# A change to a kernel

A Trainium2 kernel in raw Bass. Each change is traced through the code before it is run; then its result is given, and at the end why.

## The inputs

From the reference program:

~~~python
D_MODEL = 1024
BATCH = 1
SEQ = 512
DEPTH = 1
HEAD_DIM = 64
DIFF_HEADS = 8
DIFF_VDIM = 2 * HEAD_DIM
NSA_HEADS = 16
NSA_GROUPS = 4
NSA_HPG = NSA_HEADS // NSA_GROUPS
CMP_BLOCK = 32
CMP_STRIDE = 16
CMP_HIDDEN = 256
SEL_BLOCK = 64
SEL_TOP = 16
WINDOW = 512
FORCED_SCORE = 1e4
D_FF = 4 * D_MODEL
ROPE_THETA = 10000.0
EPS = 1e-6
Q_BLOCK = 128
DIFF_QK = DIFF_HEADS * 2 * HEAD_DIM
DIFF_V = DIFF_HEADS * DIFF_VDIM
NSA_Q = NSA_HEADS * HEAD_DIM
NSA_KV = NSA_GROUPS * HEAD_DIM
NSA_GATE = NSA_HEADS * 3
MERGE_GATE = 2 * D_MODEL
COLUMN_SPLITS = (DIFF_QK, DIFF_QK, DIFF_V, NSA_Q, NSA_KV, NSA_KV, NSA_KV, NSA_KV, NSA_KV, NSA_KV, NSA_GATE, MERGE_GATE)
D_IN = DIFF_QK * 2 + DIFF_V + NSA_Q + 6 * NSA_KV + NSA_GATE + MERGE_GATE
DEPTH_2 = 2
N_HEADS_A = D_MODEL // HEAD_DIM
WIDTH_A = N_HEADS_A * HEAD_DIM
N_Q_HEADS_B = D_MODEL // HEAD_DIM
N_KV_HEADS_B = 4
GROUP_B = N_Q_HEADS_B // N_KV_HEADS_B
WIDTH_B = N_Q_HEADS_B * HEAD_DIM
WINDOW_2 = 128
def setup_inputs(seed=0):
    out = dict(first_inputs(seed))
    for name, value in second_inputs(seed + 1).items():
        if name != "x":
            out[name + "_2"] = value
    return out
def setup_inputs(seed=0):
    import zlib
    import numpy as np
    out = dict(_drawn_inputs(seed))
    spreads = {}
    factors = {'ln_mix_g': 3.172,
     'diff_q_norm_g': 5.131,
     'diff_k_norm_g': 6.444,
     'diff_lambda_q1': 8.0,
     'diff_lambda_k2': 3.293,
     'diff_subln_g': 5.649,
     'nsa_q_norm_g': 8.0,
     'nsa_k_norm_g': 8.0,
     'cmp_pos_k': 8.0,
     'cmp_pos_v': 3.539,
     'ln_mlp_g': 3.121,
     'norm_a_g_2': 8.0,
     'b_forget_2': 8.0,
     'qnorm_a_g_2': 8.0,
     'knorm_a_g_2': 8.0,
     'kv_norm_g_2': 8.0,
     'knorm_b_g_2': 8.0,
     'norm_b_g_2': 8.0,
     'qnorm_b_g_2': 8.0,
     'sinks_2': 55.136}
    for name, (base, spread) in spreads.items():
        noise = np.random.default_rng([zlib.crc32(name.encode()), seed]).standard_normal(out[name].shape)
        drawn = base * np.exp(spread * noise) if base else spread * noise
        out[name] = __import__('jax').numpy.asarray(drawn.astype(out[name].dtype))
    for name, factor in factors.items():
        out[name] = (out[name] * factor).astype(out[name].dtype)
    return out
~~~

## The kernel

This version passes the check below. Parts that the changes do not touch are left out, as marked.

~~~python
from contextlib import ExitStack
import concourse.bass as bass
import numpy as np
from concourse import mybir
F32 = mybir.dt.float32
F32R = mybir.dt.float32r
BF16 = mybir.dt.bfloat16
I32 = mybir.dt.int32
ALU = mybir.AluOpType
ACT = mybir.ActivationFunctionType
AX = mybir.AxisListType
P = 128
# ... lines 13 to 33 left out
N_FORGET, N_ANGLE = 18, 10
# ... lines 35 to 40 left out
def plan():
    runs = {}
    runs["diff_in"] = (
        [(f"dq{i}", "w_in", DQ + W * i, 0, 2, "tok", "ht", ("norm", W * i, 8, "dq")) for i in range(2)]
        + [(f"dk{i}", "w_in", DK + W * i, 0, 2, "tok", "ht", ("norm", 1024 + W * i, 8, "dk")) for i in range(2)]
        + [(f"dv{i}", "w_in", DV + W * i, 0, 2, "tok", "ht", ("plain", 2048 + W * i)) for i in range(2)]
        + [(f"mg0{i}", "w_in", MG + W * i, 0, 2, "col", "ht", ("act", "Sigmoid", "mx", i)) for i in range(2)])
    runs["nsa_in"] = (
        [(f"pd{i}", "w_proj_diff", W * i, 0, 2, "col", "ys", ("gate_mul", i)) for i in range(2)]
        + [("kc", "w_in", KC, 0, 2, "tok", "ht", ("plain", 1024))]
        + [(f"nq{i}", "w_in", NQ + W * i, 0, 2, "tok", "ht", ("norm", W * i, 8, "nq")) for i in range(2)]
        + [("ks", "w_in", KS, 0, 2, "tok", "ht", ("norm", 1536, 4, "ks")),
           ("kw", "w_in", KW, 0, 2, "tok", "ht", ("norm", 2048, 4, "kw")),
# ... lines 54 to 63 left out
    runs["fox_in"] = (
        [("fq0", "w_in_a_2", FQ, 0, 2, "tok", "ht", ("norm", 0, 8, "fq")),
         ("fg", "w_in_a_2", FG, 0, 0, "narrow", "ht", ("narrow", 16)),
         ("fq1", "w_in_a_2", FQ + W, 0, 2, "tok", "ht", ("norm", W, 8, "fq"))]
        + [(f"fk{i}", "w_in_a_2", FK + W * i, 0, 2, "tok", "ht", ("norm", 1024 + W * i, 8, "fk")) for i in range(2)]
# ... lines 69 to 71 left out
    runs["swa_in"] = (
        [("skv", "w_kv_2", 0, 0, 2, "tok", "ht", ("norm", 1024, 4, "sk"))]
        + [(f"sq{i}", "w_in_b_2", W * i, 0, 2, "tok", "ht", ("norm", W * i, 8, "sq")) for i in range(2)])
# ... lines 75 to 77 left out
    for name, groups in runs.items():
        out[name] = []
        for n, w, c, r, units, kind, src, then in groups:
# ... lines 81 to 83 left out
            rotated = then[0] == "norm" and then[3] not in ("fq", "fk")
# ... lines 85 to 94 left out
            normed += then[0] == "norm"
# ... lines 96 to 98 left out
class Unit:
# ... lines 100 to 105 left out
    def first(self):
        return isinstance(self.n, int) and self.n < 2
class Attention:
    def __init__(self, name, units, stage=0, banded=False, lead=0, run=None):
# ... lines 110 to 112 left out
        self.lead, self.run, self.steps = lead, run, NT * units
# ... lines 114 to 152 left out
FOX = Attention("fox", 8, lead=1, run="fox_side")
SWA = Attention("swa", 8, banded=True, lead=2, run="swa_side")
def program(nc, I, out):
    RUNS = plan()
    LAST = {a: [g for r in RUNS.values() for g in r if g["by"] == a][-1]["freed"] for a in ("act", "dve")}
    with ExitStack() as ctx:
        KB = 1024
        at = {"ht": 0, "raw": 32, "spl": 48, "qkv": 80, "mx": 128, "y": 144, "sc": 160}
        arena = ctx.enter_context(nc.sbuf_tensor("arena", [P, 188 * KB // 4], F32))
        base = nc.sbuf_base - 188 * KB
        def region(name, where, shape, dt=F32, plus=0):
            return nc.alloc_sbuf_tensor_at(name, [P, *shape], dt, offset=base + at[where] * KB + plus)
# ... lines 165 to 237 left out
        CUMD = nc.dram_tensor("decay_sums", [1, 16 * 3 * S], BF16).ap()
# ... lines 239 to 256 left out
        f_link, f_tr, cum_out, fox_ck0, fox_ck1 = [sem(x) for x in (
            "f_link", "f_tr", "cum_out", "fox_ck0", "fox_ck1")]
# ... lines 259 to 290 left out
        NARROW_2 = [g for g in RUNS["fox_in"] if g["kind"] == "narrow"][0]
# ... lines 292 to 295 left out
        FORGET_BANK = 4 * (RUNS["fox_in"][5]["group"] % 2)
        MEAN_BANK = 4 * (RUNS["nsa_in"][0]["group"] % 2)
        SUB_BANK = 4 - MEAN_BANK
        NEXT_GROUP = [RUNS[r][0]["group"] for r in ("diff_in", "mlp", "fox_in", "swa_in")]
        SIDE = {a.name: RUNS[a.run][0] for a in (FOX, SWA)}
# ... lines 301 to 337 left out
        def _(sp):
            def weights(groups, skip=0, only=None):
                units = [(g, u) for g in groups for u in range(g["units"])][skip:][:only]
# ... lines 341 to 368 left out
            def stage_units(a, pieces):
# ... lines 370 to 375 left out
                def v(m):
                    if not m.first():
# ... lines 378 to 423 left out
            narrow_weights(NARROW_2, used=1)
# ... lines 425 to 430 left out
            weights(RUNS["fox_in"], only=4)
            sp.wait_ge(freed["dve"], RUNS["mlp"][-1]["freed"])
            sp.dma_start(XD, X[:].rearrange("p t n -> p (t n)")).then_inc(x_parked, 16)
            weights(RUNS["fox_in"], skip=4)
            sp.wait_ge(f_link, N_FORGET + 5)
# ... lines 436 to 466 left out
        def _(act):
# ... lines 468 to 487 left out
            def split_hi(n, hold=()):
# ... lines 489 to 491 left out
                for w in hold:
# ... lines 493 to 508 left out
            def evict(g):
# ... lines 510 to 516 left out
                        act.activation(R2[:, b], PS[:, b0 + b], ACT.Relu)\
                           .then_inc(u_relu if b < 3 else freed["act"], 1)
                    for b in range(4):
                        act.wait_ge(u_sq, 4 * g["relus"] + b + 1)
                        act.activation(UU[:, HI, k0 + b], R2[:, b], ACT.Copy).then_inc(u_hi, 1)
                    return
                if then[0] == "mix":
                    for k in range(4 * then[1], 4 * then[1] + 4):
                        act.wait_ge(g_add, k + 1)
                        act.activation(HT[:, HI, k], GG[:, k], ACT.Copy).then_inc(g_hi, 1)
                if g["by"] != "act":
                    return
                if then[0] == "narrow":
                    n = then[1]
                    act.wait_ge(nw_used, 1 if n == 48 else 3)
                    act.activation(NCM[0:n], PS[0:n, b0], ACT.Copy).then_inc(nw_cm, 1)
                    if n == 48:
                        narrow_out(g)
                    return
                act.wait_ge(unit_used, g["unit"] + g["units"])
                if then[0] in ("norm", "plain"):
                    for t in range(NT):
                        last = act.activation(QKV[:, t, then[1]:then[1] + W], PS[:, b0 + t], ACT.Copy)
                    last.then_inc(freed["act"], 1)
                elif then[0] == "act":
                    for b in range(4):
                        last = act.activation(ACC[then[2]][:, 4 * then[3] + b], PS[:, b0 + b],
                                              ACT.Sigmoid if then[1] == "Sigmoid" else ACT.Silu)
                    last.then_inc(freed["act"], 1)
            def narrow_out(g):
                n = g["then"][1]
                src = PS[:, 4 * (g["group"] % 2) + 3].rearrange("p (t n) -> p t n", n=P)[:, :, 0:n]
                act.wait_ge(nw_used, 2 if n == 48 else 4)
                act.activation(GT[:] if n == 48 else FL[:, 0], src, ACT.Sigmoid if n == 48 else ACT.Copy)\
                   .then_inc(freed["act"], 1)
            def root(g):
                if g["then"][0] == "norm":
# ... lines 554 to 560 stand in the diff
                if not primed:
                    for n in (start, start + 1):
                        split_hi(n, hold)
                if first:
                    first()
                for k, g in enumerate(groups):
                    if k in at:
                        at[k]()
                    if k:
                        evict(groups[k - 1])
                        root(groups[k - 1])
# ... lines 572 to 577 stand in the diff
                            act.activation(XN[:, t, 0:W], X[:, t, 0:W], ACT.Square, accum_out=XS[:, 0, t:t + 1])
                if norm:
                    norm_x(norm, groups[-1])
                else:
                    evict(groups[-1])
                    root(groups[-1])
            def norm_x(k, g):
                for t in range(NT):
                    if k == 0:
                        act.wait_ge(x_in[t // 2], 16)
                        act.activation(XN[:, t], X[:, t], ACT.Square, accum_out=XS[:, 1, t:t + 1]).then_inc(x_sq, 1)
                        act.wait_ge(x_sq, t + 1)
                    else:
                        act.wait_ge(*((x_res, (NT - 1) * (k - 1) + t + 1) if t < NT - 1 else (freed["dve"], g["freed"])))
                        act.activation(XN[:, t, W:D], X[:, t, W:D], ACT.Square, accum_out=XS[:, 3, t:t + 1])\
                           .then_inc(x_sq, 1)
                        act.wait_ge(x_ms, NT * (k - 1) + t + 1)
                    act.activation(XS[:, 2, t:t + 1], XS[:, 1, t:t + 1], ACT.Sqrt, bias=EPSC[:], scale=1.0 / D)\
                       .then_inc(x_rt, 1)
                if k == 0:
                    act.wait_ge(ln_in, 16 * 5 + 2)
                for kt in range(KT):
                    act.wait_ge(x_tr, KT * k + kt + 1)
                    act.activation(HT[:, HI, kt], PS[:, bank_of(k, kt)], ACT.Copy,
                                   scale=1.0 if k == 3 else LNG[:, k, kt:kt + 1]).then_inc(x_hi, 1)
            def attend(a):
                s = A[a.name]
                def exps(m, t):
                    idx = NT - 1 - t
                    if idx == 0 and not m.first():
                        act.wait_ge(s["pt_tr"], 4 * (m.n - 1))
                    w = a.width(t) + a.sink
                    for h in range(2):
                        act.wait_ge(s["mx"], 8 * m.n + 2 * idx + h + 1)
                        p = PB[:, m.slot, h, a.offset(t):a.offset(t) + w]
                        last = act.activation(p, PS[:, 2 * (idx % 2) + h, 0:w], ACT.Exp, bias=NM[:, m.slot, h, t:t + 1],
                                              accum_out=LS[:, m.slot, h, t:t + 1])
# ... lines 615 to 623 left out
                def high_qk(m, i):
                    act.wait_ge(s["tk" if i else "tq"], m.n + 1)
                    if i == 0 and not m.first():
# ... lines 627 to 728 left out
            def narrow_hi(i, n):
                act.wait_ge(nw_full, 16 * (i + 1))
                act.wait_ge(nw_zero, i + 1)
                for half in range(2):
                    act.activation(narrow_split(HI, half, n), NW[:, 4 * half:4 * half + 4, 0:n], ACT.Copy)\
                       .then_inc(nw_hi, 1)
# ... lines 735 to 749 left out
                for k in range(KT):
                    act.wait_ge(y_t, k + 1)
                    act.activation(YS[:, HI, k], Y[:, k], ACT.Copy).then_inc(y_hi, 1)
            def hidden(i):
                act.wait_ge(c_hid, i + 1)
                if i:
                    act.wait_ge(c_out, 1)
                act.activation(HID[:].rearrange("p m n -> p (m n)"), PS[:, c_bank(7 if i else 5) + 2 * i, 0:248],
                               ACT.Gelu_apprx_tanh).then_inc(c_gelu, 1)
            def key_root():
                act.wait_ge(c_link, 5)
                act.activation(CS[0:124, 2:3], CS[0:124, 1:2], ACT.Sqrt).then_inc(c_root, 1)
            def compressed():
                hidden(1)
                act.wait_ge(c_tr, 3)
                act.wait_ge(consts, 11)
                for h in range(2):
                    r = slice(HD * h, HD * h + HD)
                    last = act.activation(KBD[r, :, h, 0:N_CMP],
                                          PS[r, 7, 0:124].rearrange("p (g n) -> p g n", n=N_CMP), ACT.Copy)
                last.then_inc(c_kb, 1)
                act.wait_ge(c_out, 2)
                for h in range(2):
                    last = act.activation(KDC[0:124, h], PS[0:124, 6, 0:HD], ACT.Copy)
                last.then_inc(c_kb, 1)
            def compressed_branch():
                act.wait_ge(c_vb, 1)
                for k in range(KT):
                    act.wait_ge(q_tr, k + 1)
                    act.activation(QC[:, k], PS[:, k], ACT.Copy).then_inc(q_kept, 1)
                for g in range(GROUPS):
                    act.wait_ge(q_link, STEP["less", g])
                    act.activation(CP[:, g], CP[:, g], ACT.Exp).then_inc(q_e, 1)
                for g in range(GROUPS):
                    act.wait_ge(q_pt, g + 1)
                    act.activation(PC[:, g], PS[:, 4 + g], ACT.Copy).then_inc(q_pc, 1)
                for k in range(KT):
                    act.wait_ge(q_o, k + 1)
                    act.activation(Y[:, k], PS[:, k % 4], ACT.Copy).then_inc(q_y, 1)
            def forget():
                narrow_out(NARROW_2)
                act.wait_ge(f_link, 2)
                act.activation(FL[:, 3], FL[:, 2], ACT.Exp, scale=-1.0).then_inc(small_act, 1)
            def lambdas():
                act.wait_ge(lam_d, 2)
                act.activation(LAM[:, 2:4], LAM[:, 0:2], ACT.Exp).then_inc(small_act, 1)
            act.wait_ge(consts, 10)
            norm_x(0, None)
            run(RUNS["diff_in"], at={1: lambdas})
            attend(DIFF)
            sub_norm()
            run(RUNS["nsa_in"], primed=True, at={3: lambda: narrow_hi(0, 48), 5: lambda: hidden(0), 7: key_root})
            compressed()
            compressed_branch()
# ... lines 804 to 810 stand in the diff
                act.activation(ANG[:, 2], ANG[:, 0], ACT.Sin)
                act.activation(ANG[:, 3], ANG[:, 1], ACT.Sin).then_inc(small_act, 1)
            run(RUNS["fox_out"], primed=True, follow=True, at={1: sines}, norm=3)
            run(RUNS["swa_in"], primed=True, follow=True)
            attend_beside(SWA)
            run(RUNS["swa_out"], primed=True)
        @block.vector
        def _(dve):
            def side_lo(n, part):
                dve.wait_ge(hi_done, 8 * n + 4 * part + 4)
                if n not in SIDE_UNITS:
                    dve.tensor_tensor(SPL[:, n % 2, LO, 2 * part:2 * part + 2], RAW[:, n % 2, 2 * part:2 * part + 2],
                                      SPL[:, n % 2, HI, 2 * part:2 * part + 2].bitcast(F32), ALU.subtract)\
                       .then_inc(lo_done, 1)
                    return
                raw, hi, dst = wide(RAW[:, n % 2]), wide(SPL[:, n % 2, HI]), wide(SPL[:, n % 2, LO])
                if n in LN_OF_UNIT:
                    for kt in range(4 * part, 4 * part + 4):
                        last = dve.scalar_tensor_tensor(dst[:, kt], raw[:, kt], LNG[:, LN_OF_UNIT[n], kt:kt + 1],
                                                        hi[:, kt].bitcast(F32), ALU.mult, ALU.subtract)
                else:
                    r = slice(4 * part, 4 * part + 4)
                    last = dve.tensor_tensor(dst[:, r], raw[:, r], hi[:, r].bitcast(F32), ALU.subtract)
                last.then_inc(lo_done, 1)
            def eighth_lo(n, k):
                dve.wait_ge(hi_done, 8 * n + k + 1)
                gain = LNG[:, LN_OF_UNIT[n], k:k + 1] if n in LN_OF_UNIT and n in SIDE_UNITS else 1.0
                last = dve.scalar_tensor_tensor(wide(SPL[:, n % 2, LO])[:, k], wide(RAW[:, n % 2])[:, k], gain,
                                                wide(SPL[:, n % 2, HI])[:, k].bitcast(F32), ALU.mult, ALU.subtract)
                if k % 4 == 3:
                    last.then_inc(lo_done, 1)
            def split_lo(n):
                if n in SIDE_UNITS:
                    side_lo(n, 0)
                    side_lo(n, 1)
                    return
                if n in LN_OF_UNIT:
# ... lines 848 to 880 left out
            def norm_one(g):
                if g["then"][0] != "norm":
# ... lines 883 to 904 left out
            def norm_two(g):
                if g["then"][0] != "norm":
# ... lines 907 to 924 left out
            def evict(g):
                then, b0 = g["then"], 4 * (g["group"] % 2)
                if then[0] == "relu2":
                    k0, n = 4 * then[1], 4 * g["relus"]
                    for b in range(4):
                        if b < 3:
                            dve.wait_ge(u_relu, 3 * g["relus"] + b + 1)
                        else:
                            dve.wait_ge(freed["act"], g["freed"])
                        dve.tensor_tensor(R2[:, b], R2[:, b], R2[:, b], ALU.mult).then_inc(u_sq, 1)
                    for b in range(4):
                        dve.wait_ge(u_hi, n + b + 1)
                        dve.tensor_tensor(UU[:, LO, k0 + b], R2[:, b], UU[:, HI, k0 + b].bitcast(F32),
                                          ALU.subtract).then_inc(u_lo, 1)
                if g["by"] != "dve":
                    return
                dve.wait_ge(unit_used, g["unit"] + g["units"])
                if then[0] == "gate_mul":
                    dve.wait_ge(freed["act"], 8)
                    for b in range(4):
                        k = 4 * then[1] + b
                        last = dve.tensor_tensor(MX[:, k], PS[:, b0 + b], MX[:, k], ALU.mult)
                    last.then_inc(freed["dve"], 1)
                elif then[0] == "mix":
                    dve.wait_ge(freed["act"], RUNS["merge"][1]["freed"])
                    for b in range(4):
                        k = 4 * then[1] + b
                        last = dve.tensor_tensor(GG[:, k], PS[:, b0 + b], GG[:, k], ALU.mult)
                    last.then_inc(freed["dve"], 1)
                    for k in range(4 * then[1], 4 * then[1] + 4):
                        dve.wait_ge(g_hi, k + 1)
                        dve.tensor_tensor(HT[:, LO, k], GG[:, k], HT[:, HI, k].bitcast(F32), ALU.subtract)\
                           .then_inc(g_lo, 1)
                elif then[0] == "residual":
                    x = X[:, :, W * then[1]:W * then[1] + W]
                    if g["weight"] == "w_out":
                        dve.wait_ge(x_in[0], 32)
# ... lines 962 to 968 stand in the diff
                if not primed:
                    for n in (start, start + 1):
                        split_lo(n)
                if first:
                    first()
                for k, g in enumerate(groups):
                    if k in at:
                        at[k]()
                    if k:
                        evict(groups[k - 1])
                        norm_one(groups[k - 1])
                    for u in range(g["units"]):
                        if g["unit"] + u + 2 < end:
# ... lines 982 to 987 stand in the diff
                    norm_x(norm, groups[-1])
                else:
                    evict(groups[-1])
                    norm_one(groups[-1])
                    norm_two(groups[-1])
            def norm_x(k, g):
                def add(t):
                    if k and t < NT:
                        dve.wait_ge(*((x_part, (NT - 1) * (k - 1) + t + 1) if t < NT - 1
                                      else (unit_used, g["unit"] + g["units"])))
                        x = X[:, t, W:D]
                        dve.tensor_tensor(x, PS[:, 4 * (g["group"] % 2) + t], x, ALU.add)\
                           .then_inc(x_res if t < NT - 1 else freed["dve"], 1)
                add(0)
                for t in range(NT):
                    n = NT * k + t + 1
                    add(t + 1)
                    if k:
                        dve.wait_ge(x_sq, n)
                        dve.tensor_tensor(XS[:, 1, t:t + 1], XS[:, 0, t:t + 1], XS[:, 3, t:t + 1], ALU.add)\
                           .then_inc(x_ms, 1)
                    dve.wait_ge(x_rt, n)
                    dve.reciprocal(XS[:, 2, t:t + 1], XS[:, 2, t:t + 1]).then_inc(x_rs, 1)
                    dve.wait_ge(x_rs, n)
                    if k:
                        dve.wait_ge(x_res if t < NT - 1 else freed["dve"],
                                    (NT - 1) * (k - 1) + t + 1 if t < NT - 1 else g["freed"])
                    dve.tensor_scalar(XN[:, t], X[:, t], XS[:, 2, t:t + 1], None, ALU.mult).then_inc(x_n, 1)
                if k == 0:
                    dve.wait_ge(ln_in, 16 * 5 + 2)
                for kt in range(KT):
                    dve.wait_ge(x_hi, KT * k + kt + 1)
                    dve.scalar_tensor_tensor(HT[:, LO, kt], PS[:, bank_of(k, kt)], 1.0 if k == 3 else LNG[:, k, kt:kt + 1],
                                             HT[:, HI, kt].bitcast(F32), ALU.mult, ALU.subtract).then_inc(x_lo, 1)
            def attend(a):
                s = A[a.name]
                def maxima(m, t):
# ... lines 1025 to 1171 left out
            def narrow_lo(i, n):
                for half in range(2):
                    dve.wait_ge(nw_hi, 2 * i + half + 1)
                    dve.tensor_tensor(narrow_split(LO, half, n), NW[:, 4 * half:4 * half + 4, 0:n],
                                      narrow_split(HI, half, n).bitcast(F32), ALU.subtract).then_inc(nw_lo, 1)
# ... lines 1177 to 1189 left out
            def forget():
                then, count = chain(f_link)
                z, e, r, u, p = (FL[:, i] for i in (1, 3, 4, 5, 7))
                dve.wait_ge(freed["act"], NARROW_2["freed"])
# ... lines 1194 to 1207 left out
                assert count[0] == N_FORGET - 1
            def decay_sums():
                dve.wait_ge(f_tr, 1)
                dve.tensor_tensor_scan(CUM[0:16], CZ[0:16], PS[0:16, FORGET_BANK], 0.0, ALU.add, ALU.add).then_inc(f_link, 1)
                left, r = CUM[0:16], slice(0, 16)
                for i in range(3):
                    dve.wait_ge(f_link, N_FORGET + 2 * i)
                    dve.tensor_copy(C3[r, i], left).then_inc(f_link, 1)
                    if i < 2:
                        dve.wait_ge(f_link, N_FORGET + 2 * i + 1)
                        dve.tensor_tensor(CREM[r, i], left, C3[r, i], ALU.subtract).then_inc(f_link, 1)
# ... lines 1219 to 1293 left out
                    elif step == "sum":
                        dve.wait_ge(q_e, g + 1)
                        ins = dve.tensor_reduce(total, rows, AX.X, ALU.add)
                    elif step == "floor":
                        ins = dve.tensor_scalar(floor, total, 1e-30, None, ALU.max)
                    elif step == "rcp":
                        ins = dve.reciprocal(rcp, floor)
                    elif step == "gate":
                        ins = dve.tensor_tensor(by_tile, by_tile, gate[:, g, :, :, 0], ALU.mult)
                    else:
                        ins = dve.tensor_tensor(by_tile, by_tile, CM1[:].unsqueeze(2).to_broadcast([P, NT, 4]), ALU.mult)
                    then(ins)
            def parameters():
                dve.wait_ge(loads, 16 * N_LOADS)
                dve.tensor_copy(CMB[:], CMA[:])
                dve.wait_ge(loads, 16 * N_LOADS)
                for name in QUERY_SETS:
                    k = SETS.index(name)
                    last = dve.tensor_scalar(GAIN[:, k], GAIN[:, k], HD ** -0.5, None, ALU.mult)
                last.then_inc(lam_d, 1)
                dve.tensor_scalar(SUBG[:], SUBG[:], 1.0 - LAMBDA_INIT, None, ALU.mult)
                for i in range(2):
                    last = dve.tensor_tensor_reduce(LAMV[:, 2 * i], LAMV[:, 2 * i], LAMV[:, 2 * i + 1], 1.0, 0.0,
                                                    ALU.mult, ALU.add, LAM[:, i:i + 1])
                last.then_inc(lam_d, 1)
                dve.wait_ge(small_act, 1)
                dve.scalar_tensor_tensor(LAM[:, 0:1], LAM[:, 3:4], -LAMBDA_INIT, LAM[:, 2:3], ALU.add, ALU.subtract)\
                   .then_inc(lam_d, 1)
            dve.wait_ge(ln_in, 16 * 5 + 1)
            dve.tensor_copy(LNG[:].rearrange("p a k -> p (a k)"), PS[:, bank_of(0, KT - 1), 0:5 * KT]).then_inc(ln_in, 1)
            norm_x(0, None)
            run(RUNS["diff_in"], at={1: parameters})
            attend(DIFF)
            sub_norm()
            run(RUNS["nsa_in"], primed=True, at={3: lambda: narrow_lo(0, 48), 4: lambda: inputs(0), 6: lambda: inputs(1), 7: key_norm})
            compressed_branch()
            dve.wait_ge(q_y, KT)
# ... lines 1331 to 1337 stand in the diff
            run(RUNS["swa_in"], primed=True, follow=True)
            attend_beside(SWA)
            run(RUNS["swa_out"], primed=True)
        @block.gpsimd
        def _(pool):
            pool.memset(IDF[:], 0.0).then_inc(consts, 1)
            pool.memset(IDB[:], 0.0).then_inc(consts, 1)
            pool.memset(CAUSAL[:], 0.0).then_inc(consts, 1)
            pool.memset(ID64[:], 0.0)
            pool.memset(BAND64[:], 0.0).then_inc(consts, 1)
            pool.memset(CAUSAL64[:], 0.0).then_inc(consts, 1)
            pool.wait_ge(consts, 5)
            for m in (IDF, IDB):
                pool.affine_select(out=m[:], in_=m[:], compare_op=ALU.not_equal, fill=1.0, base=0,
                                   pattern=[[-1, P]], channel_multiplier=1).then_inc(consts, 1)
            pool.affine_select(out=CAUSAL[:], in_=CAUSAL[:], compare_op=ALU.is_ge, fill=MASKED, base=0,
                               pattern=[[-1, P]], channel_multiplier=1).then_inc(consts, 1)
            pool.memset(ONES[:], 1.0 / P).then_inc(consts, 1)
            pool.memset(EPSC[:], EPS).then_inc(consts, 1)
            pool.memset(KBD[:], 0.0).then_inc(consts, 1)
            pool.memset(ONEB[:], 1.0).then_inc(consts, 1)
            for h in range(2):
                r = slice(HD * h, HD * h + HD)
                pool.wait_ge(consts, 12 + h)
                pool.affine_select(out=ID64[r], in_=ID64[r], compare_op=ALU.not_equal, fill=1.0, base=0,
                                   pattern=[[HD, 2], [-1, P]], channel_multiplier=1)
                pool.affine_select(out=CAUSAL64[r], in_=CAUSAL64[r], compare_op=ALU.is_ge, fill=MASKED, base=0,
                                   pattern=[[HD, 2], [-1, P]], channel_multiplier=1)
                last = pool.affine_select(out=BAND64[r], in_=BAND64[r], compare_op=ALU.is_ge, fill=MASKED, base=-1,
                                          pattern=[[-HD, 2], [1, P]], channel_multiplier=-1)
                last.then_inc(consts, 1)
            pool.wait_ge(consts, 14)
            small = []
            for i, nm in enumerate(("diff_q_norm_g", "diff_k_norm_g", "nsa_q_norm_g")):
                small.append((GAIN[:, i], I[nm][0:1, :].partition_broadcast(P)))
            for b in range(2):
                small.append((GAIN[:, 3 + b], I["nsa_k_norm_g"][0, 1 + b:2 + b, :].partition_broadcast(P)))
# ... lines 1375 to 1397 left out
            def norm_parts(g):
# ... lines 1399 to 1402 left out
                if g["then"][0] != "norm":
# ... lines 1404 to 1423 left out
            def run(groups):
                for g in groups:
                    norm_parts(g)
# ... lines 1427 to 1476 left out
            run(RUNS["diff_in"])
# ... lines 1478 to 1481 left out
            run(RUNS["nsa_in"])
# ... lines 1483 to 1485 left out
            run(RUNS["merge"])
            clear_narrow(RUNS["mlp"][-1])
            run(RUNS["fox_in"])
            attend_beside(FOX)
            run(RUNS["swa_in"])
            attend_beside(SWA)
        @block.tensor
        def _(pe):
# ... lines 1494 to 1511 left out
                    if k % 2 == 0:
                        pe.wait_ge(lo_done, 2 * n + k // 2 + 1)
                    if g["name"] in needs:
                        ready, base = needs[g["name"]]
                        kt = UK * u + k
                        pe.wait_ge(ready, base + (max(kt + 1, 4) if ready is x_lo else kt + 1))
                    for b in range(4):
                        last = product(g, u, k, b)
                last.then_inc(unit_used, 1)
            def bank_free(g):
                for r in RUNS.values():
                    for o in r:
                        if o["group"] == g["group"] - 2 and o["kind"] != "side":
                            pe.wait_ge(freed[o["by"]], o["freed"])
                for a in (FOX, SWA):
                    s, side = A[a.name], SIDE[a.name]["group"]
                    if g["group"] == side + 1:
                        pe.wait_ge(*need(a, "e", a.steps))
                    if g["group"] == side + 2:
                        pe.wait_ge(*need(a, "pt_a", a.steps))
                        pe.wait_ge(*need(a, "pt_b", a.steps))
                        pe.wait_ge(*need(a, "o", a.units))
                        pe.wait_ge(*need(a, "kept", SIDE_TILES))
            def narrow(g, i):
                n, b = g["then"][1], 4 * (g["group"] % 2)
                pe.wait_ge(nw_lo, 2 * i + 2)
                for kt in range(KT):
                    for j, (x, y) in enumerate(((HI, HI), (HI, LO), (LO, HI))):
                        k = P * (kt % 4)
                        last = pe.matmul(PS[:, b], NWS[:, 2 * y + kt // 4, 2560 + k:2560 + k + P], HT[:, x, kt],
                                         start=(kt == 0 and j == 0), stop=(kt == KT - 1 and j == 2))
                last.then_inc(nw_used, 1)
            def narrow_across(g, i):
                n, b = g["then"][1], 4 * (g["group"] % 2)
                pe.wait_ge(nw_cm, i + 1)
                for t in range(NT):
                    last = pe.transpose(PS[:, b + 3, P * t:P * t + n], NCM[0:n, P * t:P * t + P], IDF[0:n, 0:n])
                last.then_inc(nw_used, 1)
# ... lines 1550 to 1556 stand in the diff
                    bank_free(g)
                    if g["kind"] == "narrow":
                        narrow(g, 0 if g["then"][1] == 48 else 1)
                    for u in range(g["units"]):
                        if norm and g is groups[-1] and u == g["units"] - 1:
# ... lines 1562 to 1567 stand in the diff
                s = A[a.name]
                pe.wait_ge(s["e"], 4 * a.units)
                pe.wait_ge(s["mx"], 8 * a.units)
                pe.wait_ge(s["pt_a"], (2 if a.is_diff else 4) * a.units)
                pe.wait_ge(s["pt_b"], (2 if a.is_diff else 4) * a.units)
                pe.wait_ge(s["o"], a.units // 2 if a.is_nsa else a.units)
            def sub_norm():
                for k in range(KT):
                    pe.wait_ge(y_sq, k + 1)
                    for t in range(NT):
                        n = NT * k + t
                        last = pe.matmul(PS[:, MEAN_BANK, n:n + 1], TS[:, k % 2, P * t:P * t + P], ONES[:, 0:1],
                                         start=True, stop=True)
                    last.then_inc(y_mean, 1)
                pe.wait_ge(y_ri, 1)
                pe.transpose(PS[0:NT * KT, MEAN_BANK + 1, 0:P], SS[:], IDF[:]).then_inc(y_mean, 1)
                pe.wait_ge(y_ri, 2)
                for k in range(KT):
                    if k >= 4:
                        pe.wait_ge(y_t, k - 3)
                    for t in range(NT):
                        n = NT * k + t
                        last = pe.matmul(PS[:, SUB_BANK + k % 4, P * t:P * t + P],
                                         IDF[0:NT * KT, n:n + 1].to_broadcast([NT * KT, P]), RR8[0:NT * KT],
                                         start=True, stop=True)
                    last.then_inc(y_mean, 1)
            def tokens_across(i):
                kc = RUNS["nsa_in"][2]
                pe.wait_ge(freed["act"], kc["freed"])
                if i:
                    pe.wait_ge(freed["act"], RUNS["nsa_in"][4]["freed"])
                for g in range(GROUPS):
                    b = c_bank(6 if i else 4) + g
                    src = QKV[:, :, 1024 + 256 * i + HD * g:1024 + 256 * i + HD * g + HD]
                    for t in range(NT):
                        n = P - (t == NT - 1)
                        pe.transpose(PS[0:HD, b, P * t + 1:P * t + 1 + n], src[0:n, t], IDF[0:n, 0:n])
# ... lines 1605 to 1789 left out
            def attend_beside(a):
# ... lines 1791 to 1876 left out
                def side(k, first, end):
                    n, cols = g["unit"] + k // 2, slice(P * (k % 2), P * (k % 2) + P)
                    for kt in range(first, end):
# ... lines 1880 to 1893 left out
                last_in = RUNS["fox_in" if a.is_fox else "swa_in"]
# ... lines 1895 to 1904 left out
                    turn(m, i)
                pe.wait_ge(consts, 14)
                scores_of(0)
                for n in range(a.steps + 2):
                    m, i = divmod(n, NT)
                    if n + 1 < a.steps:
                        scores_of(n + 1)
                    if n >= 2:
                        values_of(n - 2)
                    if 1 <= n <= a.steps:
                        turn_p(n - 1)
                    part(m, i)
            norm_x(0, None)
            run(RUNS["diff_in"])
            pe.wait_ge(freed["act"], 8)
            attend(DIFF)
            banks_left(DIFF)
            sub_norm()
            def keys_out_values_in():
                pe.wait_ge(freed["act"], RUNS["nsa_in"][5]["freed"])
                second_layer(0)
                first_layer(1)
            pe.wait_ge(loads, 16 * N_LOADS)
            run(RUNS["nsa_in"], at={4: lambda: tokens_across(0), 5: lambda: first_layer(0),
                                    6: lambda: tokens_across(1), 7: keys_out_values_in})
            narrow_across(RUNS["nsa_in"][-1], 0)
            pe.wait_ge(freed["act"], RUNS["nsa_in"][-1]["freed"])
            pe.wait_ge(n_done, 8)
            compressed()
            compressed_branch()
            attend(NSA)
            banks_left(NSA)
            run(RUNS["merge"], norm=1)
            run(RUNS["mlp"], norm=2)
            def forget_across():
                pe.wait_ge(freed["act"], RUNS["fox_in"][3]["freed"])
                pe.wait_ge(f_link, N_FORGET - 1)
# ... lines 1942 to 1949 stand in the diff
            attend_beside(SWA)
            run(RUNS["swa_out"])
def constants():
    half = HD // 2
    inv = np.float32(10000.0) ** (-np.arange(half, dtype=np.float32) / np.float32(half))
    ang = np.arange(S, dtype=np.float32)[:, None] * inv[None, :]
    by_tile = lambda x: np.ascontiguousarray(x.reshape(NT, P, half).transpose(1, 0, 2))
    centre = np.arange(N_CMP, dtype=np.float32) * CMP_STRIDE + np.float32((CMP_BLOCK - 1) / 2.0)
    cang = np.tile(centre[:, None] * inv[None, :], (GROUPS, 1))
    sel = np.zeros((GROUPS * N_CMP, GROUPS, 4, 32), np.float32)
    for g in range(GROUPS):
        for n in range(N_CMP):
            sel[g * N_CMP + n, g, :, n] = 1.0
    block = (np.arange(P)[:, None] // 32 % 2 == np.arange(P)[None, :] // HD).astype(np.float32)
    end = np.arange(32) * CMP_STRIDE + CMP_BLOCK - 1
    token = np.arange(NT)[None, :] * P + np.arange(P)[:, None]
    seen = (end[None, None, :] <= token[:, :, None]) & (np.arange(32) < N_CMP)
    inv2 = (np.float32(500000.0) ** (-np.arange(0, ROT2, 2, dtype=np.float32) / np.float32(ROT2)))[None, :]
    return {"inv_freq_2": inv2.astype(np.float32), "cos_table": by_tile(np.cos(ang)), "sin_table": by_tile(np.sin(ang)),
            "cmp_cos": np.cos(cang), "cmp_sin": np.sin(cang), "cmp_sel": sel.reshape(GROUPS * N_CMP, GROUPS, P),
            "cmp_block": block, "cmp_mask": np.where(seen, 0.0, MASKED).astype(np.float32),
            "cmp_seen": np.ascontiguousarray(seen.any(-1).astype(np.float32))}
def kernel(**inputs):
    import concourse.bacc as bacc
    from concourse.bass_utils import run_bass_kernel_spmd
    nc = bacc.Bacc("TRN2", target_bir_lowering=False, num_devices=1)
    arrays = {name: np.ascontiguousarray(a) for name, a in {**inputs, **constants()}.items()}
    I = {name: nc.dram_tensor(name, a.shape, mybir.dt.from_np(a.dtype), kind="ExternalInput").ap()
         for name, a in arrays.items()}
    out = nc.dram_tensor("out", (1, S, D), F32, kind="ExternalOutput").ap()
    program(nc, I, out)
    return run_bass_kernel_spmd(nc, [arrays], core_ids=[0]).results[0]["out"]
~~~

## The check

Each version is built for the chip and then run in the instruction-level simulator with its race detector on. The run must end, and the outputs must be finite and agree with the reference within bounds. A version can fail by a data race, a semaphore race, a deadlock, NaN or inf, wrong values, a read of memory that it has not written, or a refusal by the build. The simulator fills memory that was never written with NaN and refuses most reads of bytes that still belong to an earlier tile.

## Change 1, to the kernel above

~~~diff
--- before.py
+++ after.py
@@ -554,7 +554,7 @@
                     n, heads = g["normed"], g["then"][2]
                     act.wait_ge(n_ms, n + 1)
                     act.activation(RT[:, 0:NT * heads], SS[:, 0:NT * heads], ACT.Sqrt).then_inc(n_rt, 1)
-            def run(groups, hold=(), primed=False, follow=False, first=None, at={}, norm=0):
+            def run(groups, hold=(), primed=False, follow=False, first=None, at={}, between={}, norm=0):
                 units = [(g, u) for g in groups for u in range(g["units"])]
                 start = units[0][0]["unit"]
                 end = start + len(units) + (2 if follow else 0)
@@ -572,6 +572,8 @@
                     for u in range(g["units"]):
                         if g["unit"] + u + 2 < end:
                             split_hi(g["unit"] + u + 2)
+                        if u == 0 and k in between:
+                            between[k]()
                     if norm and k == len(groups) - 1:
                         act.wait_ge(freed["dve"], groups[k - 1]["freed"])
                         for t in range(NT):
@@ -804,7 +806,7 @@
             attend(NSA)
             run(RUNS["merge"], hold=[(A["nsa"]["pt_tr"], 4 * NSA.units)], follow=True, first=split_y, norm=1)
             run(RUNS["mlp"], primed=True, follow=True, norm=2)
-            run(RUNS["fox_in"], primed=True, follow=True, at={0: lambda: narrow_hi(1, 16), 3: forget})
+            run(RUNS["fox_in"], primed=True, follow=True, at={0: lambda: narrow_hi(1, 16)}, between={2: forget})
             attend_beside(FOX)
             def sines():
                 act.wait_ge(p_link, N_ANGLE)
@@ -962,7 +964,7 @@
                     if g["weight"] == "w_out_a_2":
                         dve.wait_ge(x_back, 16)
                     dve.tensor_tensor(x, PS[:, b0:b0 + 4], x, ALU.add).then_inc(freed["dve"], 1)
-            def run(groups, primed=False, follow=False, first=None, at={}, norm=0):
+            def run(groups, primed=False, follow=False, first=None, at={}, between={}, norm=0):
                 units = [(g, u) for g in groups for u in range(g["units"])]
                 start = units[0][0]["unit"]
                 end = start + len(units) + (2 if follow else 0)
@@ -982,6 +984,8 @@
                             split_lo(g["unit"] + u + 2)
                         if k and u == 0:
                             norm_two(groups[k - 1])
+                        if u == 0 and k in between:
+                            between[k]()
                     if k and not g["units"]:
                         norm_two(groups[k - 1])
                 if norm:
@@ -1331,7 +1335,8 @@
             attend(NSA)
             run(RUNS["merge"], follow=True, first=split_y, norm=1)
             run(RUNS["mlp"], primed=True, follow=True, norm=2)
-            run(RUNS["fox_in"], primed=True, follow=True, at={0: lambda: narrow_lo(1, 16), 3: forget, 5: decay_sums})
+            run(RUNS["fox_in"], primed=True, follow=True, at={0: lambda: narrow_lo(1, 16), 3: forget},
+                between={4: decay_sums})
             dve.wait_ge(cum_out, 16)
             attend_beside(FOX)
             run(RUNS["fox_out"], primed=True, follow=True, at={1: angles}, norm=3)
@@ -1550,7 +1555,7 @@
             needs = {"dq0": (x_lo, 0), "pd0": (y_lo, 0), "pn0": (y_lo, KT), "wo0": (g_lo, 0), "up00": (x_lo, KT),
                      "dn00": (u_lo, 0), "dn10": (u_lo, 2 * KT), "fq0": (x_lo, 2 * KT), "foa0": (y_lo, 2 * KT),
                      "skv": (x_lo, 3 * KT), "sob0": (y_lo, 3 * KT)}
-            def run(groups, norm=0, at={}):
+            def run(groups, norm=0, at={}, between={}):
                 for n, g in enumerate(groups):
                     if n in at:
                         at[n]()
@@ -1562,6 +1567,8 @@
                             last_unit(g, u, g["unit"] + u)
                         else:
                             unit(g, u, g["unit"] + u)
+                        if u == 0 and n in between:
+                            between[n]()
                 if norm:
                     norm_x(norm, groups[-2])
             def banks_left(a):
@@ -1942,8 +1949,8 @@
                 for t in range(NT):
                     last = pe.transpose(PS[0:16, FORGET_BANK, P * t:P * t + P], FL[:, 7, t], IDF[:])
                 last.then_inc(f_tr, 1)
-                pe.wait_ge(f_link, N_FORGET)
-            run(RUNS["fox_in"], at={3: lambda: narrow_across(NARROW_2, 1), 5: forget_across})
+            run(RUNS["fox_in"], at={5: lambda: pe.wait_ge(f_link, N_FORGET)},
+                between={2: lambda: narrow_across(NARROW_2, 1), 4: forget_across})
             attend_beside(FOX)
             run(RUNS["fox_out"], norm=3)
             run(RUNS["swa_in"])
~~~

### Trace

**Step 1, the diff in order.**
- ACT `run`: gains `between`, called after the split of a group's unit 0.
- ACT `fox_in`: `forget` moves from `at` 3 to `between` 2. It touches `nw_used`, `FL`, `freed["act"]`, `f_link` and `small_act`.
- DVE `run`: gains `between`, called after `split_lo` and `norm_two` of unit 0.
- DVE `fox_in`: `forget` stays at 3. `decay_sums` moves from `at` 5 to `between` 4 and touches `f_tr`, `CUM`, `C3`, `CREM`, FORGET_BANK and `f_link`.
- PE `run`: gains `between`, called after unit 0's matmuls.
- PE `forget_across`: loses its trailing `pe.wait_ge(f_link, N_FORGET)`, which becomes `at` 5. The rest moves to `between` 4.
- PE `narrow_across(NARROW_2, 1)`: moves from `at` 3 to `between` 2. It writes bank b+3 and increments `nw_used`.

**Step 2, groups and banks.** `fox_in` begins 0 `fq0` (2 units), 1 `fg` (0 units, narrow), 2 `fq1` (2 units), 3 `fk0`, 4 `fk1`, and 5 is in left-out lines. Call fq0's units U and U+1. Then fq1 has U+2 and U+3, fk0 has U+4 and U+5, and fk1 has U+6 and U+7. The bank half is `4 * (group % 2)`, so groups 1, 3 and 5 share one half and groups 0, 2 and 4 the other. FORGET_BANK is bank 0 of the odd half.

**Step 3, PE `narrow_across` after U+2.** Does it write a bank that group 2 is filling? Its banks lie in group 1's half, while fq1 fills the other. Its input NCM is guarded by `pe.wait_ge(nw_cm, i + 1)`, value 2. ACT supplies that in `evict(groups[1])` at k=2, after `nw_used` reaches 3, which `narrow` issued at group 1. Group 3 reuses the half only after `bank_free` waits for group 1's `freed["act"]`. The early position is sound for the banks.

**Step 4, ACT at k=2.** The order is now:
1. `evict(groups[1])`: waits `nw_used` 3, copies NCM, and increments `nw_cm` to 2.
2. u=0: `split_hi(U+4)`.
3. `between[2]`, which is `forget`: `narrow_out` waits `nw_used` 4, then increments `freed["act"]` to NARROW_2's value. Next comes `act.wait_ge(f_link, 2)`.
4. u=1: `split_hi(U+5)`.

Can `nw_used` reach 4? PE reaches `narrow_across` after unit U+2, whose splits were issued while ACT and DVE were at group 0. From PE, `split_hi(U+4)` can at most need an SPL slot that U+2 held, since slots go by n%2, and PE finishes U+2 before `narrow_across`. That wait is met, and ACT comes to `f_link` 2.

**Step 5, who raises `f_link` to 2?** The printed increments are in DVE code: `then, count = chain(f_link)` in `forget`, and `decay_sums`. The assertion `count[0] == N_FORGET - 1` gives 17 from `forget`, and the scan brings it to 18, matching `pe.wait_ge(f_link, N_FORGET)`. Values 1 and 2 therefore come from DVE's `forget`. ACT's own `forget` step increments only `freed["act"]` and `small_act`, so nothing on ACT can satisfy its own wait.

**Step 6, when does DVE reach `forget`?** It is still `at={..., 3: forget}`, so it starts at the head of k=3, after both trips of k=2. Those trips are:
- k=2, u=0: `split_lo(U+4)`, then `norm_two(groups[1])`, which closes on a non-norm group.
- k=2, u=1: the condition is `g["unit"] + u + 2 < end`, that is U+2+1+2 = U+5. Four units fk0 and fk1 alone lie beyond U+3, so U+5 < end holds and `split_lo(U+5)` runs.

What does `split_lo(U+5)` wait for? The body for ordinary units is partly left out. The printed variants wait on `hi_done`: `dve.wait_ge(hi_done, 8 * n + k + 1)` and `dve.wait_ge(hi_done, 8 * n + 4 * part + 4)`. The low part subtracts `SPL[:, n % 2, HI]`, so it needs ACT's high part of the same unit. With n = U+5, `hi_done` must pass 8(U+5).

**Step 7, does ACT supply it?** The increments stand in the omitted body of `split_hi`. Per unit the count is 8, and ACT calls the function once per unit in order. `split_hi(U+5)` is called only at ACT's k=2, u=1, which now comes after `forget`. ACT sits at `act.wait_ge(f_link, 2)` with `hi_done` at no more than 8(U+5).

The cycle:
- ACT waits `f_link` 2 before it issues `split_hi(U+5)`.
- DVE waits `hi_done` above 8(U+5) inside `split_lo(U+5)` before it reaches `forget`.
- `forget` on DVE is the source of `f_link` 2.

Could ACT run past its wait to later work? Each engine has one instruction stream with its own program counter, and the Trainium skill's GPU-like overview of the NeuronCore has engines meeting only through semaphores. The tensor engine page of the Trainium skill calls the ACT and DVE queues strict FIFO, so the later split cannot overtake.

Was this cycle absent before? Formerly ACT called `forget` at the head of k=3, after `split_hi(U+5)`. DVE could finish k=2 and enter its own `forget` at the same head. The move on ACT alone removed that pairing.

**Step 8, can PE or SP break it?** PE does U+2, `narrow_across` and U+3, then `bank_free` for group 3. Next it can do unit U+4, whose high and low parts exist, and stops at U+5 for `lo_done`. SP only loads RAW. Neither increments `f_link` or `hi_done` in the printed lines.

**Step 9, the `between` 4 pair.** PE's `forget_across` after U+6 waits for `fox_in[3]`'s `freed["act"]`, which ACT's `evict(groups[3])` raises at k=4 before the splits, and for `f_link` 17 from DVE's k=3. DVE's `decay_sums` after `split_lo` at k=4, u=0 waits `f_tr` 1 from PE. Does PE need anything DVE issues later? Unit U+6 was split at k=3, so no. Transposes go to the odd half after group 3 is freed, and group 5 waits `f_link` 18 at its head, so the scan has read the bank before group 5 writes. This part holds.

**Step 10, weighing.** Bank reuse and the decay-sum move close. The ACT and DVE circular wait depends on no timing: it is met on every schedule in `fox_in` group 2, before any output is written. The forecast is a hang, resting on `split_hi` being the source of `hi_done`, which its calls and counts support although its body is partly left out.

Verdict before the run: it deadlocks (chance of passing: 3 in 100).

### Result

The version deadlocked.

~~~text
DeadlockException: Deadlock detected!
simulate(): machine quiescent with 45 timeline(s) still parked — deadlock:
  core 0 I-12319: parked on SemWait { wait: SyncWait { sync_type: semaphore, id: 103, ant_name: Some("lo_done"), wait_mode: sem_ge_imm, wait_value: Some(159), wait_reg: None }, receive_overhead_ns: 29 }
  core 0 I-1233
~~~

## Trying a fix

Step 7 found this cycle. PE's `lo_done` wait `2 * n + k // 2 + 1` gives 159 for n = 79, k = 0: likely U+5, the low half DVE cannot make. The message is cut after that entry. DVE's `forget` must move beside ACT's, keeping the early placement.

~~~diff
--- before.py
+++ after.py
@@ -1336,6 +1336,6 @@
             run(RUNS["merge"], follow=True, first=split_y, norm=1)
             run(RUNS["mlp"], primed=True, follow=True, norm=2)
-            run(RUNS["fox_in"], primed=True, follow=True, at={0: lambda: narrow_lo(1, 16), 3: forget},
-                between={4: decay_sums})
+            run(RUNS["fox_in"], primed=True, follow=True, at={0: lambda: narrow_lo(1, 16)},
+                between={2: forget, 4: decay_sums})
             dve.wait_ge(cum_out, 16)
             attend_beside(FOX)
~~~

DVE now enters `forget` after `split_lo(U+4)`, needing only ACT's `narrow_out`, which PE's `narrow_across` already allows. It raises `f_link` to 2 before either engine touches U+5, so both go on. All counts keep their order: 17 from `forget`, 18 from the scan. The remaining risks are a wait or buffer overlap in the left-out body of `forget`, and the `between` 4 pair, which has not yet run; step 9 holds on the printed lines. Chance of passing: 86 in 100.

The patched version passed the check.

The pass confirms that pairing the two `forget` calls ends the deadlock; it was not run on a chip. It cures the fault and keeps every early placement, but `split_lo(U+5)` now stands behind DVE's whole `forget`. "must move beside ACT's" is too strong: ACT's `f_link` wait behind `split_hi(U+5)` also breaks the cycle. "needing only ACT's `narrow_out`" and "likely U+5" rest partly on left-out lines.

## Why change 1 failed

The rule that decides the case is program order on each engine: a wait may not stand before work that the engine meeting it must first consume. It comes from the order of calls in each `run`. Before the change, both `forget` calls stood at the head of k=3, behind both halves of U+5. A chip would hang too: the Trainium skill's architecture page gives each engine its own instruction stream, synchronized only through semaphores.

The trace in hindsight. The forecast before the run was right, by the real cause. Steps 6 and 7 decided it. Step 8's prediction that PE stops at U+5 for `lo_done` fits the message if U is 74; the absolute unit numbers are not printed. Step 8's "SP only loads RAW" is too narrow: the printed SP code also stores `X` to `XD` and later waits for `f_link`. Neither raises `f_link` or `hi_done`, so the forecast is unchanged.

Steps 6 and 7 rested partly on the left-out bodies of `split_lo` and `split_hi`, and step 2 on left-out group numbering. The deadlock supports the first two. The patched version keeps PE's two `between` entries and DVE's `between` 4, so its pass agrees with steps 3 and 9 in the simulator.

To carry over. When a helper on one engine moves ahead of a production step, list every wait inside it. For each, check whether the engine that meets it must first consume what the delayed step produces. If so, move the partner's helper as well, or move only the part whose waits allow it.
